# A change to a kernel

A Trainium2 kernel in raw Bass. Each change is traced through the code before it is run; then its result is given, and at the end why.

## The inputs

From the reference program:

~~~python
D_MODEL = 1024
BATCH = 1
SEQ = 1024
DEPTH = 1
PLE_DIM = 256
MIX_WIDTH = D_MODEL
POOL_WIDTH = MIX_WIDTH // 2
POOL_WINDOWS = (2, 4, 8, 16)
N_POOL_GROUPS = len(POOL_WINDOWS)
POOL_GROUP = POOL_WIDTH // N_POOL_GROUPS
HEAD_DIM = 64
ATTN_WIDTH = MIX_WIDTH - POOL_WIDTH
N_Q_HEADS = ATTN_WIDTH // HEAD_DIM
N_KV_HEADS = 2
GQA_GROUP = N_Q_HEADS // N_KV_HEADS
KV_WIDTH = N_KV_HEADS * HEAD_DIM
IN_WIDTH = POOL_WIDTH + ATTN_WIDTH + 2 * KV_WIDTH
WINDOW = 128
BLOCK = 128
D_FF = 4 * D_MODEL
LN_EPS = 1e-5
DEEPNORM_ALPHA = (2 * DEPTH) ** 0.25
DEEPNORM_BETA = (8 * DEPTH) ** -0.25
NEG_INF = -1e30
CHUNK = 64
N_PREV_CHUNKS = 8
BAND = (N_PREV_CHUNKS + 1) * CHUNK
H_A = 8
H_B = 8
W_A = H_A * HEAD_DIM
W_B = H_B * HEAD_DIM
W_MIX = W_A + W_B
W_IN = 3 * W_MIX
REL_CLIP = 128
SB_BLOCK = 128
D_FF_2 = 2816
CONV_WIDTH = 3
N_MOD = 6
EPS = 1e-6
_drawn_inputs = setup_inputs
def setup_inputs(seed=0):
    out = dict(first_inputs(seed))
    for name, value in second_inputs(seed + 1).items():
        if name != "x":
            out[name + "_2"] = value
    return out
def setup_inputs(seed=0):
    import zlib
    import numpy as np
    out = dict(_drawn_inputs(seed))
    spreads = {}
    factors = {'attn_sinks': 8.0, 'ln1_b': 2.676, 'b_ple_gate': 8.0, 'conv_b_2': 5.569}
    for name, (base, spread) in spreads.items():
        noise = np.random.default_rng([zlib.crc32(name.encode()), seed]).standard_normal(out[name].shape)
        drawn = base * np.exp(spread * noise) if base else spread * noise
        out[name] = __import__('jax').numpy.asarray(drawn.astype(out[name].dtype))
    for name, factor in factors.items():
        out[name] = (out[name] * factor).astype(out[name].dtype)
    return out
~~~

## The kernel

This version passes the check below. Parts that the changes do not touch are left out, as marked.

~~~python
import concourse.bass as bass
from concourse import mybir
from contextlib import ExitStack
F32 = mybir.dt.float32
F32R = mybir.dt.float32r
I32 = mybir.dt.int32
ALU = mybir.AluOpType
ACT = mybir.ActivationFunctionType
ds = bass.ds
P = 128
D = 1024
S = 1024
KT = D // P
RT = S // P
HB = 512
# ... lines 16 to 39 left out
def stream_table():
    table, unit, tile, chunk, loads = {}, 0, 0, 0, [0, 0]
    for name, n, units in SEGMENTS:
        rows, at = [], list(loads)
        t = 0
        for c, u in enumerate(units):
# ... lines 46 to 58 left out
SEG = stream_table()
# ... lines 60 to 75 left out
def build(nc, x, p, w_in, w_pool, pool_scale, attn_sinks, w_out, ln1_g, ln1_b, w_ff1, w_ff2,
# ... lines 77 to 83 left out
    with ctx:
        ctx.enter_context(nc.allow_non_contiguous_dma("per-feature vectors go to partitions"))
        def sem(name):
            return ctx.enter_context(nc.semaphore(name))
# ... lines 88 to 119 left out
        def qkv_set(name, q_at, kv_at):
            return dict(
                q=(place(f"q_hi{name}", [P, S], F32R, q_at), place(f"q_lo{name}", [P, S], F32R, q_at + 4 * KB)),
                k=(place(f"k_hi{name}", [P, S], F32R, kv_at), place(f"k_lo{name}", [P, S], F32R, kv_at + 4 * KB)),
# ... lines 124 to 192 left out
        ident_r = small("ident_r", [P, P], F32R)
        drop_r = small("drop_r", [P, P], F32R)
# ... lines 195 to 227 left out
        pd = ctx.enter_context(nc.psum_tensor("pd", [P, 2, 2 * HB], F32))
# ... lines 229 to 274 left out
        oc_hi = sem("oc_hi")
        oc_lo = sem("oc_lo")
        sink_e = sem("sink_e")
        yp_hi = sem("yp_hi")
        yp_lo = sem("yp_lo")
        row_rd = sem("row_rd")
        bias_cp = sem("bias_cp")
        gb_rows = sem("gb_rows")
        cv_done = sem("cv_done")
        silu_done = sem("silu_done")
        g_in = sem("g_in")
        o_done = sem("o_done")
        row_done = sem("row_done")
        stat_in = sem("stat_in")
        std_done = sem("std_done")
        shift_rdy = sem("shift_rdy")
        tp_odd = sem("tp_odd")
        gb_in = sem("gb_in")
        ada_in = [sem("ada_in0"), sem("ada_in1")]
        ada_used = sem("ada_used")
        ada_full = sem("ada_full")
        ada_mm = sem("ada_mm")
        c_ready = sem("c_ready")
        p_in = sem("p_in")
        ple_done = sem("ple_done")
        ple_free = sem("ple_free")
        xt_ready = sem("xt_ready")
        back_mm = sem("back_mm")
        back_cp = sem("back_cp")
        gate_half = sem("gate_half")
        sig_half = sem("sig_half")
        sq_cols_rdy = sem("sq_cols_rdy")
        sq_added = sem("sq_added")
        sq_total = sem("sq_total")
        sq_rows = sem("sq_rows")
        rms_rows = sem("rms_rows")
        rdiag_rdy = sem("rdiag_rdy")
        r_cast = sem("r_cast")
        xs_rdy = sem("xs_rdy")
        mod_f = sem("mod_f")
        mod_hi = sem("mod_hi")
        mod_lo = sem("mod_lo")
        ss_done = sem("ss_done")
        sq_done = sem("sq_done")
        diag_rdy = sem("diag_rdy")
        bc_mm = sem("bc_mm")
        ext_in = sem("ext_in")
        bias_in = sem("bias_in")
        bias_mm = sem("bias_mm")
        bias_rdy = sem("bias_rdy")
        b_s = sem("b_s")
        b_keep = sem("b_keep")
        b_stick = sem("b_stick")
        b_w = sem("b_w")
        b_t = sem("b_t")
        b_wh = sem("b_wh")
        b_ws = sem("b_ws")
        b_pv = sem("b_pv")
        o_cp = sem("o_cp")
        c0_done = sem("c0_done")
        c0_free = sem("c0_free")
        oa_sq = sem("oa_sq")
        ob_sq = sem("ob_sq")
        m2_sum = sem("m2_sum")
        m2_sq = sem("m2_sq")
        m2_rms = sem("m2_rms")
        ob_rms = sem("ob_rms")
        m2_rinv = sem("m2_rinv")
        m2_row = sem("m2_row")
        fin_rdy = sem("fin_rdy")
        stored = [sem("stored0"), sem("stored1")]
        def row_base(name):
            return {"h1": 0, "h2": 8}[name]
        TILE = {n: SEG[n]["tile"] for n in SEG}
        CH = {n: SEG[n]["chunk"] for n in SEG}
        UN = {n: SEG[n]["unit"] for n in SEG}
        T_FF, T_UP = TILE["ffa"], TILE["upa"]
        NC2 = SEG["up"]["n"]
        order = [s_[0] for s_ in SEGMENTS]
        TPJ, n_ = {}, 0
# ... lines 355 to 361 stand in the diff
            hh, qt, c = BSTEPS[z % NB]
            nt = qt - 3 if c else min(qt + 1, 4)
            return z // NB, hh, qt, c, nt, 0 if c else qt + 1 - nt
        def half_of(z):
            pair, hh, qt = stick_step(z)[:3]
            return pair * 4 + qt // 4 * 2 + hh
        def half_ended(z):
            return half_of(z) if 0 <= z < NS and stick_step(z)[2:4] in ((3, 0), (7, 1)) else None
        JOBS1 = [("Q", 0), ("Q", 1)]
        JOBS2 = [("V", 0), ("V", 1), ("Q", 0), ("Q", 1), ("K", 0), ("K", 1), ("T", 0), ("T", 1)]
        NJ1, NJ2, NL2 = len(JOBS1), len(JOBS2), 6
        def job_plan(jobs, before, steps, total):
            work = [(e, kind, half, k) for e, (kind, half) in enumerate(jobs) if kind != "T" for k in range(KT)]
            parts = [[] for _ in range(total)]
            rest = work[before:]
            for g, w in enumerate(rest):
                parts[g * steps // len(rest)].append(w)
            for e, (kind, half) in enumerate(jobs):
                if kind == "T":
                    parts[total - 2 + half].append((e, kind, half, KT - 1))
            return work[:before], parts
        def s_at(W, s):
            return (s % 2) * HB if W * P <= HB else 0
        def ahead(W):
            return 2 if W * P <= HB else 1
        PLAN1 = job_plan(JOBS1, 0, 11, 16)
        N1 = 64
        PLAN_A = job_plan(JOBS2, KT, 14, 16)
        PLAN_B = job_plan(JOBS2, 0, 21, NB)
        ALONE = [("V", 0), ("Q", 0), ("V", 1), ("Q", 1), ("K", 0), ("K", 1), ("T", 0), ("T", 1)]
        def step1(g):
            j, s = g // 16, g % 16
            return j, s // 8, s % 8, min(s % 8, 1) + 1
        def ended(part):
            return [(e, kind, half) for e, kind, half, k in part if k == KT - 1]
        def unit_of(name, i, c):
            seg = SEG[name]
            u, slot, load, t = seg["rows"][c]
            def val(per, base):
                return base if i is None else i * per + base
            if u == "M":
                j = sum(r_[0] == "M" for r_ in seg["rows"][:c])
                hi, lo = mv_hi[:, j % 4, :], mv_lo[:, j % 4, :]
                free = (m_rows, val(8, 8 * CH[name])) if j == 0 else None
                if name == "out2":
                    hi, lo = (w0_hi[:, j, :], w0_lo[:, j, :]) if j < 4 else (w1_hi[:, j - 4, :], w1_lo[:, j - 4, :])
                    free = (c0_done, 16) if j >= 4 else None
            else:
                T = TILE[name] + t
                nk = 10 if name == "gate" else 8
                hi = st_hi[:, T % 2, 0:nk, :].rearrange("p k n -> p (k n)")
                lo = st_lo[:, T % 2, 0:nk, :].rearrange("p k n -> p (k n)")
                free = (tile_done, val(seg["tiles"], T - 1))
                if (name, c) == ("in2a", 1):
                    hi, lo = (w_[:, :, :].rearrange("p k n -> p (k n)") for w_ in (wq_hi, wq_lo))
                    free = None
            return (hi, lo, raw[:, slot, 0:10 * P if name == "gate" else D], free, (raw_in[slot], val(seg["per"][slot], load)),
                    val(seg["units"], UN[name] + c + 1))
        def block_of(name, n):
            return (n + 4) % 8 if name == "m2" else n % 8
        block = ctx.enter_context(nc.Block())
        @block.sync
        def _(sp):
            w_in_t = w_in.rearrange("(k p) n -> p k n", p=P)
            ff1_t = w_ff1.rearrange("(k p) n -> p k n", p=P)
            gate_t = w_ple_gate.rearrange("(k p) n -> p k n", p=P)
            ple_t = w_ple.rearrange("(k p) n -> p k n", p=P)
            in2_t = w_in2.rearrange("(k p) n -> p k n", p=P)
            up_t = w_up.rearrange("(k p) n -> p k n", p=P)
            def raw_k(slot, a, b):
                return raw[:, slot, a * P:b * P].rearrange("p (k n) -> p k n", n=P)
            def room(name, i, c):
                g = UN[name] + c
                if i is None:
                    if g >= 2:
                        sp.wait_ge(w_ready, g - 1)
                else:
                    sp.wait_ge(w_ready, i * SEG[name]["units"] + (g - 1))
            for c, (u, slot, _, _) in enumerate(SEG["in"]["rows"]):
                room("in", None, c)
# ... lines 442 to 459 left out
            for n, ln in enumerate((ln1_g, ln1_b, ln2_g, ln2_b)):
# ... lines 461 to 482 left out
            def ff_units(name, i, i0):
                m, t = 0, 0 if name == "ffa" else 3
                for c, (u, slot, _, _) in enumerate(SEG[name]["rows"]):
# ... lines 486 to 499 left out
            with sp.Fori(0, SEG["gate"]["n"]) as i:
                for c, (u, slot, _, _) in enumerate(SEG["gate"]["rows"]):
# ... lines 502 to 504 left out
            def in2_load(name, base, i, c):
                _, slot, _, _ = SEG[name]["rows"][c]
# ... lines 507 to 519 left out
            for c, (u, slot, _, _) in enumerate(SEG["out2"]["rows"]):
                if c == 4:
                    sp.wait_ge(b_pv, 3 * NB)
# ... lines 523 to 525 left out
            def up_load(name, i, c, base, t, m):
                _, slot, _, _ = SEG[name]["rows"][c]
# ... lines 528 to 555 left out
        def _(pool):
# ... lines 557 to 645 left out
        def _(pe):
            pe.wait_ge(base_consts, 1)
            def passes(out_ap, a_hi, a_lo, b_hi, b_lo, start, stop, check=False):
                pe.matmul(out_ap, a_hi, b_hi, start=start, stop=False, skip_group_check=check)
                pe.matmul(out_ap, a_hi, b_lo, start=False, stop=False, skip_group_check=check)
                return pe.matmul(out_ap, a_lo, b_hi, start=False, stop=stop, skip_group_check=check)
            def transposes(name, src, kts, halves=(0, 1)):
                for half in halves:
                    for n, kt in enumerate(kts):
# ... lines 655 to 680 left out
            def half_tile(name, slot, half, turn=False):
                for n in range(KT):
# ... lines 683 to 686 left out
                    last = passes(pd[:, slot, half * HB:(half + 1) * HB], st_hi[:, slot, k, :], st_lo[:, slot, k, :],
# ... lines 688 to 699 left out
            def tile_mm(slot, halves=None, nk=8):
                for half in range(2):
                    if halves:
                        halves(half)
                    for k in range(nk):
                        last = passes(pd[:, slot, half * HB:(half + 1) * HB], st_hi[:, slot, k, :],
# ... lines 706 to 721 left out
            def row_mm(r, hi, lo, ks, nk, w):
                slot = (r + 1) % 2
                for n in range(2):
                    for j in range(nk):
                        last = passes(pd[:, slot, n * HB:(n + 1) * HB], hi[:, ks + j, r * P:(r + 1) * P],
# ... lines 727 to 739 left out
            for half in range(2):
                for k in range(KT):
# ... lines 742 to 749 left out
                    last = passes(pd[:, 0, half * HB:(half + 1) * HB], st_hi[:, 0, k, :], st_lo[:, 0, k, :],
# ... lines 751 to 753 left out
            def pool_mix(g):
# ... lines 755 to 758 left out
                for half in range(2):
                    last = passes(pt[:, half, :], pwr_hi[:, g, :], pwr_lo[:, g, :],
# ... lines 761 to 769 left out
            def product(bank, slot, half, k):
                return passes(pd[:, 0, bank * HB:(bank + 1) * HB], st_hi[:, slot, k, :], st_lo[:, slot, k, :],
                              actT_hi[:, k, half * HB:(half + 1) * HB], actT_lo[:, k, half * HB:(half + 1) * HB],
                              k == 0, k == KT - 1)
            def jobs1(j, part):
                for e, _, half, k in part:
# ... lines 776 to 783 left out
            def jobs2(i, q, part):
                for e, kind, half, k in part:
# ... lines 786 to 794 left out
                    if kind == "T":
                        for r in range(4):
                            last = pe.transpose(pd[:, 0, half * HB + r * P:half * HB + (r + 1) * P],
# ... lines 798 to 802 left out
            def soft_pair(W, prob, pT_hi, pT_lo, kv, st, i, per, pair, qk_ready, v_ready, before, beside):
                (q_hi, q_lo), (k_hi, k_lo), v = kv["q"], kv["k"], kv["v"]
                def scores(s):
                    hh, qt = s // 8, s % 8
                    n = min(qt, W - 1) + 1
                    k0 = (qt - n + 1) * P
# ... lines 809 to 812 left out
                    b = slice(64 * hh, 64 * hh + 64)
                    for c0 in range(0, n * P, HB):
                        c1 = min(c0 + HB, n * P)
                        last = passes(pd[:, 1, s_at(W, s) + c0:s_at(W, s) + c1], q_hi[b, qt * P:(qt + 1) * P],
                                      q_lo[b, qt * P:(qt + 1) * P], k_hi[b, k0 + c0:k0 + c1],
                                      k_lo[b, k0 + c0:k0 + c1], True, True)
# ... lines 819 to 827 left out
                def outputs(s):
                    hh, qt = s // 8, s % 8
                    n = min(qt, W - 1) + 1
                    if s == 0:
                        v_ready()
                        if st or pair:
                            pe.wait_ge(o_done, i * 2 + pair)
                    if s == 8:
                        pe.wait_ge(o_head, i * 2 + (pair + 1))
                    pe.wait_ge(pt_lo_s, i * per + (st + s + 1))
                    o = pt[:, qt // 4, (qt % 4) * P:(qt % 4 + 1) * P]
                    for j in range(n):
                        kt = qt - n + 1 + j
                        pe.matmul(o.rearrange("p (a b) -> p a b", b=64), pT_hi[:, s % 2, j * P:(j + 1) * P],
                                  v[:, kt, :, hh, :],
                                  start=j == 0, stop=False, skip_group_check=True)
                        last = pe.matmul(o[:, 0:64], pT_lo[:, s % 2, j * P:(j + 1) * P], v[:, kt, 0, hh, :],
                                         start=False, stop=j == n - 1, skip_group_check=True)
# ... lines 846 to 869 left out
            def scores1(g):
                j, hh, qt, n = step1(g)
                (q_hi, q_lo), (k_hi, k_lo) = att1[j % 2]["q"], att1[j % 2]["k"]
                if g >= 2:
                    pe.wait_ge(nm_ready, g - 1)
                if hh == qt == 0:
                    pe.wait_ge(jb_lo, NJ1 * j + 2)
                b, k0 = slice(64 * hh, 64 * hh + 64), (qt + 1 - n) * P
                passes(pd[:, 1, g % 2 * HB:g % 2 * HB + n * P], q_hi[b, qt * P:(qt + 1) * P],
                       q_lo[b, qt * P:(qt + 1) * P], k_hi[b, k0:k0 + n * P],
                       k_lo[b, k0:k0 + n * P], True, True, True).then_inc(s_done, 1)
# ... lines 881 to 889 left out
            def values1(hh, kt, q, n, col, first):
                v = att1[0]["v"]
                return passes(pt[:, q // 4, (q % 4) * P:(q % 4 + n) * P],
# ... lines 893 to 895 left out
            def outputs1(g):
                j, hh, qt, _ = step1(g)
# ... lines 898 to 900 left out
                if qt == 0:
                    return
                if qt in (1, 4) and f:
                    pe.wait_ge(o_evac, 2 * f - (qt == 1))
                pe.wait_ge(pt_lo_s, g + 1)
                kt = qt - 1
# ... lines 907 to 911 left out
                if qt == 7:
# ... lines 913 to 947 left out
            def early_rows(i, ch, name, nk, waits, last_in):
                at = 0 if name in ("ffb", "upb") else i
                for r in (1, 0):
                    waits(r)
                    slot = (r + 1) % 2
                    for n in range(2):
                        for j in range(nk - 1):
                            passes(pd[:, slot, n * HB:(n + 1) * HB], hid_hi[:, j, r * P:(r + 1) * P],
# ... lines 956 to 959 left out
                for r in (0, 1):
                    slot = (r + 1) % 2
                    for n in range(2):
                        done = passes(pd[:, slot, n * HB:(n + 1) * HB], hid_hi[:, j, r * P:(r + 1) * P],
# ... lines 964 to 1005 left out
            def gate_tile(c):
# ... lines 1007 to 1009 left out
                for half in range(2):
                    for k in range(KT):
                        last = passes(pd[:, slot, half * HB:(half + 1) * HB], st_hi[:, slot, k, :],
# ... lines 1013 to 1017 left out
            def ple_tile(c):
# ... lines 1019 to 1022 left out
                for half in range(2):
                    for k in range(2):
                        last = passes(pt[:, at + half, :], st_hi[:, slot, 8 + k, :], st_lo[:, slot, 8 + k, :],
# ... lines 1026 to 1030 left out
                if c:
                    pe.wait_ge(back_cp, c)
                for r in range(RT):
                    last = pe.transpose(pt[:, 2 + r // 4, (r % 4) * P:(r % 4 + 1) * P],
                                        xT[:, c, r * P:(r + 1) * P], ident[:, :])
                last.then_inc(back_mm, 1)
            def square_rows(half):
                pe.wait_ge(sq_total, half + 1)
                for r in range(4):
                    last = pe.matmul(pd[:, 0, half * HB + r:half * HB + r + 1],
                                     sq_sum[:, half * HB + r * P:half * HB + (r + 1) * P], ones[:, 0:1],
                                     start=True, stop=True)
                last.then_inc(sq_rows, 1)
            def spread_rows(half):
                pe.wait_ge(rdiag_rdy, half + 1)
                for r in range(4):
                    last = pe.matmul(pt[:, half, r * P:(r + 1) * P], ones[:, :], rdiag[:, 4 * half + r, :],
                                     start=True, stop=True)
                last.then_inc(r_cast, 1)
            def alone(kind, half, k):
                w = {"V": (st_hi[:, 0], st_lo[:, 0]), "Q": (wq_hi, wq_lo), "K": (st_hi[:, 1], st_lo[:, 1])}[kind]
                c = slice(half * HB, (half + 1) * HB)
                last = passes(pd[:, 1 if kind == "Q" else 0, c], w[0][:, k, :], w[1][:, k, :], actT_hi[:, k, c],
                              actT_lo[:, k, c], k == 0, k == KT - 1, True)
                if k == KT - 1:
                    last.then_inc(jb_done, 1)
            for c in range(KT - 1):
                if c >= 2:
                    gate_tile(c)
                ple_tile(c)
                if c >= 2:
                    back_tile(c - 2)
            ple_tile(7)
            back_tile(5)
            gate_tile(7)
            pe.wait_ge(t_free, TILE["gate"] + 7)
            square_rows(0)
            back_tile(6)
            pe.wait_ge(ple_free, 8)
            spread_rows(0)
            square_rows(1)
            back_tile(7)
            pe.wait_ge(w_ready, UN["in2a"] + 2)
            for half in range(2):
                if half:
                    pe.wait_ge(t_free, TILE["in2a"])
                for k in range(KT):
                    pe.wait_ge(mod_lo, 8 * half + k + 1)
                    alone("V", half, k)
                    alone("Q", half, k)
                    if (half, k) == (0, 1):
                        spread_rows(1)
            pe.wait_ge(w_ready, UN["in2a"] + 3)
            for half in range(2):
                pe.wait_ge(jb_hi, 4 * NJ1 + (3 if half else 1))
                for k in range(KT):
                    alone("K", half, k)
            for half in range(2):
                pe.wait_ge(jb_lo, 4 * NJ1 + 3 + half)
                for r in range(4):
                    last = pe.transpose(pd[:, 0, half * HB + r * P:half * HB + (r + 1) * P],
                                        v_cols[:, (4 * half + r) * P:(4 * half + r + 1) * P], ident[:, :])
                last.then_inc(jb_done, 1)
            def bias_flip(i, pp):
                pe.wait_ge(bias_in, i * 32 + (16 * pp + 16))
                for hh in range(2):
                    if hh:
                        pe.wait_ge(bias_cp, i * 4 + (2 * pp + hh))
                    for c0 in range(0, NA, HB):
                        c1 = min(c0 + HB, NA)
                        last = pe.matmul(pt[:, 2 + c0 // HB, 0:c1 - c0], flip[:, :], bias_up[:, hh, c0:c1],
                                         start=True, stop=True)
                    last.then_inc(bias_mm, 1)
            def split_up_to(i, pp, n):
                pe.wait_ge(jb_lo, i * (2 * NL2) + (4 * NJ1 + NL2 * pp + n))
            with pe.Fori(0, 2) as i:
                for pp in range(2):
                    def before():
                        jobs2(i, pp + 1, PLAN_A[0])
                        bias_flip(i, pp)
# ... lines 1111 to 1131 stand in the diff
                if z >= 2:
                    pe.wait_ge(b_ws, z - 1)
                for j in range(nt):
                    last = pe.transpose(pt[:, 2 + z % 2, j * P:(j + 1) * P], stick[:, z % 3, j * P:(j + 1) * P],
                                        ident[:, :])
                last.then_inc(b_t, 1)
            def outputs3(z):
                pair, hh, qt, c, nt, kt0 = stick_step(z)
                v = att2[pair % 2]["v"]
                if z % NB == 0:
                    pe.wait_ge(jb_lo, 4 * NJ1 + NL2 * (5 + pair))
                    if pair == 0:
                        pe.wait_ge(o_done, 8)
                if qt % 4 == c == 0 and half_of(z) >= 2:
                    pe.wait_ge(o_rows, half_of(z) - 1)
                pe.wait_ge(b_ws, z + 1)
                o = pt[:, hh, (qt % 4) * P:(qt % 4 + 1) * P]
                for j in range(nt):
                    pe.matmul(o.rearrange("p (a b) -> p a b", b=64), wt_hi[:, z % 2, j * P:(j + 1) * P],
                              v[:, kt0 + j, :, hh, :], start=j == c == 0, stop=False, skip_group_check=True)
                    last = pe.matmul(o[:, 0:64], wt_lo[:, z % 2, j * P:(j + 1) * P], v[:, kt0 + j, 0, hh, :],
                                     start=False, stop=j == nt - 1 and (c == 1 or qt < 4), skip_group_check=True)
                last.then_inc(b_pv, 1)
            def spread_gate(n0, bank):
                for n in range(8):
                    last = pe.matmul(bank[:, n * P:(n + 1) * P], ones[:, :], diag[:, n0 + n, :], start=True, stop=True)
                last.then_inc(bc_mm, 1)
            def turn_mixed(b, bank):
                if b < 8:
                    half, src = b // 4, rows2[:, :, b % 4 * P:(b % 4 + 1) * P]
                else:
                    half, src = b // 4 - 2, rows2[:, :, HB + b % 4 * P:HB + (b % 4 + 1) * P]
                for r in range(4):
                    last = pe.transpose(bank[:, r * P:(r + 1) * P], src[:, 4 * half + r, :], ident[:, :])
                last.then_inc(tp_done, 1)
            def first_half_row(n):
                r, h = n // 2, n % 2
                if n == 0:
                    pe.wait_ge(w_ready, UN["out2"] + 4)
                    pe.wait_ge(tp_lo, TPJ["o2"] + 8)
                if n >= 2:
                    pe.wait_ge(c0_free, n - 1)
                for j in range(4):
                    last = passes(pd[:, 0, h * HB:(h + 1) * HB], actT_hi[:, j, r * P:(r + 1) * P],
                                  actT_lo[:, j, r * P:(r + 1) * P], w0_hi[:, j, h * HB:(h + 1) * HB],
                                  w0_lo[:, j, h * HB:(h + 1) * HB], j == 0, j == 3)
                last.then_inc(c0_done, 1)
            def beside3(s):
                if s == 72:
                    pe.wait_ge(jb_lo, 4 * NJ1 + NL2 * 8)
                    pe.wait_ge(diag_rdy, 1)
                    spread_gate(0, pd[:, 0, :])
                elif 73 <= s < 77:
                    for b in range(2 * (s - 73), 2 * (s - 72)):
                        if b < 2:
                            pe.wait_ge(gb_rows, 1)
                        else:
                            pe.wait_ge(tp_lo, TPJ["o2"] + b - 1)
                        turn_mixed(b, pd[:, 0, b % 2 * HB:(b % 2 + 1) * HB])
                elif 77 <= s < 93:
                    first_half_row(s - 77)
                elif 93 <= s < 97:
                    b = s - 85
                    if b == 8:
                        pe.wait_ge(o_rows, 14)
                        pe.wait_ge(c0_free, 16)
                    elif b >= 10:
                        pe.wait_ge(tp_lo, TPJ["o2"] + b - 1)
# ... lines 1200 to 1213 stand in the diff
                row(r, 0, CH["out2"] + 1, actT_hi, actT_lo, 4, 4, (w1_hi, w1_lo))
            pe.sem_inc(m_rows, 8)
            pe.sem_inc(tile_done, 24)
            pe.wait_ge(m_free, 8 * CH["out2"] + 8)
            pe.wait_ge(w_ready, UN["out2"] + 8)
            pe.wait_ge(tp_lo, TPJ["o2"] + 12)
            second_row(0)
            second_row(1)
            pe.wait_ge(o_rows, 16)
            for b in range(12, 16):
                if b >= 14:
                    pe.wait_ge(tp_lo, TPJ["o2"] + b - 1)
                turn_mixed(b, pt[:, 2 + b % 2, :])
            spread_gate(8, pt[:, 0:2, :].rearrange("p a b -> p (a b)"))
            second_row(2)
            second_row(3)
            pe.wait_ge(tp_lo, TPJ["o2"] + 16)
            pe.wait_ge(gb_rows, 2)
            for r in range(4, RT):
                second_row(r)
                early_turns("m2", r)
            def up_chunk(i, name, nh, first, last=False):
                at = 0 if i is None else i
                per = 0 if i is None else 8
                for j in range(2 if name == "ups" else 1, 2 * nh + (not last)):
                    chunk_tile(name, at, j, per, nh, first, 8 * CH[name] - 2 + j if j < 3 else None)
                ready = first + 2 * nh
                if not last:
                    pe.wait_ge(x_used, at * per + ready)
                    pe.wait_ge(w_ready, at * SEG[name]["units"] + (UN[name] + nh))
                    for r in range(RT):
                        if r < 2:
                            pe.wait_ge(t_free, at * per + (ready + r))
                        row(r, at, CH[name], hid_hi, hid_lo, 0, nh, (mv_hi, mv_lo))
                else:
                    def waits(r):
                        pe.wait_ge(t_free, ready - r)
                        pe.wait_ge(m_free, 8 * CH[name] + r - 1)
                        if r:
                            pe.wait_ge(x_used, ready - 2)
                            pe.wait_ge(w_ready, UN[name] + nh)
                    early_rows(0, CH[name], name, nh, waits, lambda: pe.wait_ge(x_used, ready))
                    for r in range(2, RT):
                        row(r, 0, CH[name], hid_hi, hid_lo, 0, nh, (mv_hi, mv_lo))
            first_tiles("m2", UN["upa"], CH["out2"] + 1)
            up_chunk(None, "ups", 2, T_UP)
            with pe.Fori(0, NC2) as i:
                up_chunk(i, "up", 4, T_UP + 4)
            up_chunk(None, "upb", 4, T_UP + 4 + 8 * NC2, True)
        @block.scalar
        def _(act):
            def vec(out_ap, in_ap):
                act.dma_start(out_ap, in_ap).then_inc(vecs, 16)
            def spread(a, off, n):
                return bass.AP(a.tensor, off, [[0, P], [1, n]])
            vec(pw[:, :, :], w_pool.rearrange("g c d -> c g d"))
            vec(pscale[:, :], pool_scale[0].rearrange("(g p) -> p g", p=P))
            vec(sink[:, :], spread(attn_sinks, 0, 8))
            vec(c_col[:, :], c_2[0].rearrange("(k p) -> p k", p=P))
            def tp_plain(name, n, hi_of):
                for b in n:
                    job = TPJ[name] + b
                    act.wait_ge(tp_done, job + 1)
                    act.activation(hi_of(b), pt[:, job % 4, :], ACT.Copy).then_inc(tp_hi, 1)
            def tp_scaled(name, scale_of, bias_of):
                for b in range(16):
                    job = TPJ[name] + b
                    act.wait_ge(tp_done, job + 1)
                    if b >= 2:
                        act.wait_ge(tp_lo, job - 1)
                    kt = b % 8
                    bias = bias_of(kt) if bias_of else 0.0
                    act.activation(evac[:, 0, (b % 2) * HB:(b % 2 + 1) * HB], pt[:, job % 4, :], ACT.Identity,
                                   bias=bias, scale=scale_of(kt)).then_inc(tp_hi, 1)
            def to_actT(nk, k0=0):
                def f(b):
                    half, kt = b // nk, b % nk
                    return actT_hi[:, k0 + kt, half * HB:(half + 1) * HB]
                return f
            def tile_out(i, per, t, buf, func=ACT.Copy, **kw):
                act.wait_ge(tile_done, i * per + (t + 1))
                if not isinstance(i, int) or t + per * i >= 2:
                    act.wait_ge(x_used, i * per + (t - 1))
                act.activation(buf[:, t % 2, :], pd[:, t % 2, :], func, **kw).then_inc(t_free, 1)
# ... lines 1298 to 1307 left out
            def job_hi(i, n, kv, ends, q, q_slot=0):
                for e, kind, half in ends:
                    act.wait_ge(jb_done, i * (2 * NJ2) + (n + e + 1))
                    src = pd[:, q_slot if kind == "Q" else 0, half * HB:(half + 1) * HB]
                    cols = slice(half * HB, (half + 1) * HB)
# ... lines 1313 to 1367 left out
            def parts1(g):
                qt, n = step1(g)[2:]
                f = g // 8
                act.wait_ge(pt_done, g + 1)
                if f:
                    act.wait_ge(ov_done, 7 * (f - 1) + min(qt + 1, 7))
                c0 = (2 * qt + 1 - n) * P
                act.activation(pT1_hi[:, c0:c0 + n * P], pt[:, 2 + g % 2, 0:n * P], ACT.Copy)\
                    .then_inc(pt_hi_s, 1)
            def evac1(f, half):
                j, hh = f // 2, f % 2
                b = slice(64 * hh, 64 * hh + 64)
# ... lines 1380 to 1421 left out
            def weight_hi(name, i, c):
                hi, _, src, free, landed, _ = unit_of(name, i, c)
# ... lines 1424 to 1460 left out
            def gate_sig(c):
# ... lines 1462 to 1464 left out
                act.activation(gate_s[:, c % 2, :], pd[:, c % 2, :], ACT.Sigmoid, bias=b_gate[:, c:c + 1])\
# ... lines 1466 to 1504 left out
            def last_sig(half):
                c = slice(half * HB, (half + 1) * HB)
# ... lines 1507 to 1511 left out
                act.activation(gate_s[:, 1, c], pd[:, 1, c], ACT.Sigmoid, bias=b_gate[:, 7:8]).then_inc(sig_half, 1)
            def last_square(half):
                c = slice(half * HB, (half + 1) * HB)
# ... lines 1515 to 1518 left out
            def last_root(half):
                act.wait_ge(sq_rows, half + 1)
                act.activation(rms[:, 4 * half:4 * half + 4], pd[:, 0, half * HB:half * HB + 4], ACT.Sqrt,
# ... lines 1522 to 1545 left out
            job_hi(0, 4 * NJ1, att2[0], [(e, kind, half) for e, (kind, half) in enumerate(ALONE)], "alone", 1)
# ... lines 1547 to 1559 left out
            def signs(z):
                n = stick_step(z)[4] * P
                x = pd[:, 1, z % 2 * HB:z % 2 * HB + n]
                act.wait_ge(b_s, z + 1)
# ... lines 1564 to 1568 left out
                act.activation(stick[:, z % 3, 0:n], x, ACT.Sigmoid).then_inc(b_stick, 1)
            def turned_hi(z):
                n = stick_step(z)[4] * P
# ... lines 1572 to 1583 left out
            def mix_weight_hi(c):
                hi, _, src, free, landed, _ = unit_of("out2", None, c)
# ... lines 1586 to 1589 left out
            def beside3(s):
# ... lines 1591 to 1595 left out
                if s == 73:
                    act.wait_ge(bc_mm, 1)
                    act.wait_ge(oa_sq, 8)
                    act.activation(mix_gate[:, :], pd[:, 0, :], ACT.Copy).then_inc(gb_rows, 1)
                if 70 <= s < 74:
                    mix_weight_hi(s - 70)
                if 74 <= s < 78:
                    for b in range(2 * (s - 74), 2 * (s - 73)):
                        mixed_hi(b, pd[:, 0, b % 2 * HB:(b % 2 + 1) * HB])
                if 93 <= s < 97:
                    mix_weight_hi(s - 89)
                if 94 <= s < 98:
                    mixed_hi(s - 86, pd[:, 0, s % 2 * HB:(s % 2 + 1) * HB])
            act.wait_ge(o_done, 8)
            for s in range(NS + 6):
                if s < NS:
                    signs(s)
                if 3 <= s < NS + 3:
                    turned_hi(s - 3)
                if 1 <= s <= 3 * NB:
                    job_hi(0, 4 * NJ1 + NJ2 * (5 + (s - 1) // NB), att2[((s - 1) // NB + 1) % 2],
                           ended(PLAN_B[1][(s - 1) % NB]), 5 + (s - 1) // NB)
# ... lines 1618 to 1627 left out
            def ob_root(half):
                c = slice(8 + 4 * half, 12 + 4 * half)
# ... lines 1630 to 1703 left out
        def _(dve):
# ... lines 1705 to 1710 left out
            link(dve.tensor_copy(ident_r[:, :], ident[:, :]))
            link(dve.tensor_copy(drop_r[:, :], drop[:, :]))
# ... lines 1713 to 1720 left out
            def T(t_, nk, k0=0):
                return lambda b: t_[:, k0 + b % nk, (b // nk) * HB:(b // nk + 1) * HB]
# ... lines 1723 to 1751 left out
            def job_lo(i, n, kv, ends, q, q_slot=0):
                for e, kind, half in ends:
# ... lines 1754 to 1756 left out
                    src = pd[:, q_slot if kind == "Q" else 0, half * HB:(half + 1) * HB]
                    cols = slice(half * HB, (half + 1) * HB)
# ... lines 1759 to 1769 left out
            def soft_pair(prob, pT_hi, pT_lo, W, bias_ap, st, sinks, o_out, i, per, jobs):
                def top(s):
# ... lines 1772 to 1776 left out
                    link(dve.tensor_tensor_reduce(out=prob[:, s % 2, 0:n], in0=pd[:, 1, s_at(W, s):s_at(W, s) + n],
# ... lines 1778 to 1792 left out
                def head_out(hh):
                    dve.wait_ge(pv_done, i * per + (st + 8 * hh + 8))
                    c = slice(8 * hh, 8 * hh + 8)
# ... lines 1796 to 1832 left out
            def top1(g):
                j, hh, qt, n = step1(g)
# ... lines 1835 to 1839 left out
                link(dve.tensor_tensor_reduce(out=logit1[:, g % 3, 0:n * P],
                                              in0=pd[:, 1, g % 2 * HB:g % 2 * HB + n * P],
# ... lines 1842 to 1852 left out
            def low1(g):
                qt, n = step1(g)[2:]
                dve.wait_ge(pt_hi_s, g + 1)
                c0 = (2 * qt + 1 - n) * P
# ... lines 1857 to 1872 left out
            def pdr(r):
                return pd[:, (r + 1) % 2, :]
# ... lines 1875 to 1884 left out
            def turned_lo(name, bs):
                for b in bs:
                    job, kt = TPJ[name] + b, b % 8
                    c = slice(b // 8 * HB, (b // 8 + 1) * HB)
# ... lines 1889 to 1931 left out
            def weight_lo(name, i, c):
                hi, lo, src, _, _, n = unit_of(name, i, c)
# ... lines 1934 to 2013 left out
            def last_sum(half):
                c = slice(half * HB, (half + 1) * HB)
# ... lines 2016 to 2020 left out
            def last_square_add(half):
                c = slice(half * HB, (half + 1) * HB)
# ... lines 2023 to 2025 left out
            def row_diag(half):
                c = slice(4 * half, 4 * half + 4)
# ... lines 2028 to 2036 left out
            def mod_rest(n):
                half, k = n // KT, n % KT
                c = slice(half * HB, (half + 1) * HB)
# ... lines 2040 to 2057 left out
            job_lo(0, 4 * NJ1, att2[0], [(e, kind, half) for e, (kind, half) in enumerate(ALONE)], "alone", 1)
# ... lines 2059 to 2074 left out
            def tails(z):
                pair, hh, qt, c, nt, kt0 = stick_step(z)
                f, n, c1 = hh, nt * P, S - (qt + 1 - kt0 - nt) * P
# ... lines 2078 to 2082 left out
                dve.wait_ge(b_stick, z + 1)
                dve.tensor_tensor(w, w, tail[:, f % 2, c1 - n + 1:c1 + 1], ALU.mult).then_inc(b_w, 1)
            def turned_lo3(z):
                n = stick_step(z)[4] * P
# ... lines 2087 to 2089 left out
            def inverse_roots(out_, sums_, width):
# ... lines 2091 to 2094 left out
                for _ in range(3):
# ... lines 2096 to 2099 left out
            def mixed_lo(b, bank):
                job, half, kt = TPJ["o2"] + b, b // 4 % 2, b // 8 * 4 + b % 4
                c = slice(half * HB, (half + 1) * HB)
# ... lines 2103 to 2105 left out
            def mix_weight_lo(c):
                hi, lo, src, _, _, n = unit_of("out2", None, c)
# ... lines 2108 to 2110 left out
            def first_half_sum(n):
                r, h = n // 2, n % 2
                c = slice(h * HB, (h + 1) * HB)
# ... lines 2114 to 2116 left out
                dve.scalar_tensor_tensor(out=half_gated[:, h, :], in0=pd[:, 0, c], scalar=rsq_a[:, r:r + 1],
# ... lines 2118 to 2120 left out
            def beside3(s):
# ... lines 2122 to 2131 left out
                if 74 <= s < 78:
                    for b in range(2 * (s - 74), 2 * (s - 73)):
                        mixed_lo(b, pd[:, 0, b % 2 * HB:(b % 2 + 1) * HB])
# ... lines 2135 to 2140 left out
                if 94 <= s < 98:
                    mixed_lo(s - 86, pd[:, 0, s % 2 * HB:(s % 2 + 1) * HB])
            link(dve.memset(tail[:, :, S:S + 1], 1.0))
            for s in range(NS + 7):
                if 1 <= s <= NS:
                    tails(s - 1)
                if 3 <= s < NS + 3:
                    turned_lo3(s - 3)
                if 1 <= s <= 3 * NB:
                    job_lo(0, 4 * NJ1 + NJ2 * (5 + (s - 1) // NB), att2[((s - 1) // NB + 1) % 2],
                           ended(PLAN_B[1][(s - 1) % NB]), 5 + (s - 1) // NB)
# ... lines 2152 to 2177 left out
            def m2_low(bs):
                for b in bs:
                    job, kt = TPJ["m2"] + b, block_of("m2", b)
                    c = slice(b // 8 * HB, (b // 8 + 1) * HB)
# ... lines 2182 to 2290 left out
~~~

## The check

Each version is built for the chip and then run in the instruction-level simulator with its race detector on. The run must end, and the outputs must be finite and agree with the reference within bounds. A version can fail by a data race, a semaphore race, a deadlock, NaN or inf, wrong values, a read of memory that it has not written, or a refusal by the build. The simulator fills memory that was never written with NaN and refuses most reads of bytes that still belong to an earlier tile.

## Change 1, to the kernel above

~~~diff
--- before.py
+++ after.py
@@ -355,7 +355,7 @@
         for name, k in (("x", 16), ("h1", 16), ("h2", 16), ("p", 4), ("o2", 16), ("m2", 16)):
             TPJ[name] = n_
             n_ += k
-        BSTEPS = [(hh, qt, c) for qt in range(8) for hh in range(2) for c in range(1 + (qt > 3))]
+        BSTEPS = [(hh, qt, c) for qt in range(8) for c in range(1 + (qt > 3)) for hh in range(2)]
         NB = len(BSTEPS)
         NS = 4 * NB
         def stick_step(z):
@@ -1111,21 +1111,26 @@
                     soft_pair(WA, prob2, pT2_hi, pT2_lo, att2[pp], 64 + 16 * pp, i, 32, 4 + pp,
                               lambda: split_up_to(i, pp, 4), lambda: split_up_to(i, pp, 6),
                               before, lambda s: jobs2(i, pp + 1, PLAN_A[1][s]))
-            def scores3(z):
-                pair, hh, qt, c, nt, kt0 = stick_step(z)
+            def scores3(z0):
+                pair, _, qt, c, nt, kt0 = stick_step(z0)
                 (q_hi, q_lo), (k_hi, k_lo) = att2[pair % 2]["q"], att2[pair % 2]["k"]
-                if z >= 2:
-                    pe.wait_ge(b_stick, z - 1)
-                if z % NB == 0:
+                if z0:
+                    pe.wait_ge(b_stick, z0)
+                if z0 % NB == 0:
                     pe.wait_ge(jb_lo, 4 * NJ1 + NL2 * (4 + pair) + 4)
-                b, k0 = slice(64 * hh, 64 * hh + 64), kt0 * P
-                o = pd[:, 1, z % 2 * HB:z % 2 * HB + nt * P]
-                last = passes(o, q_hi[b, qt * P:(qt + 1) * P], q_lo[b, qt * P:(qt + 1) * P],
-                              k_hi[b, k0:k0 + nt * P], k_lo[b, k0:k0 + nt * P], True, c == 1, True)
+                k0 = kt0 * P
+                o = [pd[:, 1, hh * HB:hh * HB + nt * P] for hh in range(2)]
+                for n, (q, k) in enumerate(((q_hi, k_hi), (q_hi, k_lo), (q_lo, k_hi))):
+                    for hh in range(2):
+                        b = slice(64 * hh, 64 * hh + 64)
+                        last = pe.matmul(o[hh], q[b, qt * P:(qt + 1) * P], k[b, k0:k0 + nt * P], start=n == 0,
+                                         stop=n == 2 and c == 1, skip_group_check=True)
+                        if n == 2 and c == 1:
+                            last.then_inc(b_s, 1)
                 if c == 0:
-                    last = pe.matmul(o[:, (nt - 1) * P:nt * P], ident_r[:, :], drop_r[:, :], start=False, stop=True,
-                                     skip_group_check=True)
-                last.then_inc(b_s, 1)
+                    for hh in range(2):
+                        pe.matmul(o[hh][:, (nt - 1) * P:nt * P], ident_r[:, :], drop_r[:, :], start=False, stop=True,
+                                  skip_group_check=True).then_inc(b_s, 1)
             def turn3(z):
                 nt = stick_step(z)[4]
                 pe.wait_ge(b_w, z + 1)
@@ -1200,14 +1205,14 @@
                     turn_mixed(b, pd[:, 0, b % 2 * HB:(b % 2 + 1) * HB])
             scores3(0)
             for s in range(NS + 4):
-                if s + 1 < NS:
-                    scores3(s + 1)
                 if s >= 4:
                     outputs3(s - 4)
                 if s < 3 * NB:
                     jobs2(0, 5 + s // NB, PLAN_B[1][s % NB])
                 else:
                     beside3(s)
+                if s and s % 2 == 0 and s < NS:
+                    scores3(s)
                 if 2 <= s < NS + 2:
                     turn3(s - 2)
             def second_row(r):
~~~

### Trace

1. Hunks in the diff's order.
 - `BSTEPS`: the loops over `c` and `hh` swap. This alters the z → (hh, qt, c) map used by PE, ACT and DVE through `stick_step`, and so the order on `tail[:, hh]`, `pt[:, hh]` and `o_rows`.
 - `scores3`: one call now issues steps z0 and z0+1 (hh 0 and 1) into the two banks of `pd[:, 1]`, with passes interleaved by hh. Its wait becomes `b_stick >= z0`. `b_s` is incremented once per hh.
 - PE main loop: `scores3(s + 1)`, formerly first in each trip, becomes `scores3(s)` on even s. It now stands after `outputs3(s - 4)` and after `jobs2` or `beside3(s)`.

2. The new map. For qt 0..3 there are 2 steps each, and for qt 4..7 there are 4 each, so NB = 8 + 16 = 24 and NS = 96. Order: z=0 (0,0,0), z=1 (1,0,0), ..., z=8 (0,4,0), z=9 (1,4,0), z=10 (0,4,1), z=11 (1,4,1), ..., z=22 (0,7,1), z=23 (1,7,1). Each even z0 and its successor share pair, qt and c, and hh = z % 2. `hh * HB` therefore equals the readers' `z % 2 * HB` in `signs`. That closes the addressing.

3. Do the interleaved score groups corrupt each other's bits? Each hh has its own 2 KiB bank: `hh * HB` is 512 fp32 further on, and nt ≤ 4 gives at most 512 columns. The Trainium skill (PSUM) says that a first matmul clears bits only in its own bank over the quadrants it writes. `start=n == 0` occurs once per bank. For c = 0 the `drop_r` matmul follows with `start=False, stop=True`, and it increments `b_s`. For c = 1 the n == 2 pass stops and increments. There is one increment per step, in z order. The operands start at partitions 0 and 64, hence different row groups, and write different banks, so no two row tiles write one bank at once. Closed.

4. Is each bank free when rewritten? `pe.wait_ge(b_stick, z0)` means signs 0..z0-1 are complete, which covers both banks' previous users z0-2 and z0-1. At z0=2 it needs b_stick 2. `signs` increments `b_stick` on its Sigmoid out of `x`. Closed by that wait.

5. Output accumulation. `start=j == c == 0` is true for j = 0 and c = 0 only. On bank `pt[:, 0]`, z=8 starts and z=10 adds. z=9 starts in `pt[:, 1]`, another bank, so it does not clear the first. The half starts wait `o_rows >= half_of(z) - 1`: z=8 is half 2 and waits 1, z=9 is half 3 and waits 2. Halves still end in order: z=6, 7, 22, 23. Values are preserved.

6. The tails. `tail[:, f % 2, ...]` with f = hh gives each head its own buffer. For z=8, c1 = 1024. For z=10, kt0 = 0 and nt = 1, so c1 = 1024 - 4·128 = 512, continuing from what z=8 left. z=9 touches the other buffer. The scan itself is left out, but the ranges agree with a continuation. No fault is visible.

7. The moved call changes which scores exist when PE blocks. Before, at trip s, scores through s+1 had been issued before `outputs3` and `beside3`. Now, at an even trip, only scores through s-1 exist at that point; `scores3(s)` comes last but for `turn3`. ACT starts its trip s with `signs(s)`, which has `act.wait_ge(b_s, z + 1)`. Question: does anything PE waits for before `scores3(s)` come from ACT's trip s or later?

8. `outputs3(s-4)` waits `b_ws >= s-3`, from `turned_lo3(s-4)` in DVE trip s-1. That trip first runs `tails(s-2)`, which needs b_stick s-1. ACT's `turned_hi(s-4)` stands in its trip s-1 after `signs(s-1)`, and scores s-1 exist. This is tight but closes. The wait at z=8 (PE s=12) for `o_rows >= 1` depends on evacuation lines that are left out. If ACT's part stood in its trip 12, it would follow `signs(12)` and block; this stays open.

9. Projection jobs in PLAN_B. There are 48 units, with part = g·21 // 48. V0 ends in part 3, V1 in 6, Q0 in 10, Q1 in 13, K0 in 17 and K1 in 20. T0 and T1 go to parts 22 and 23 by `parts[total - 2 + half]`. At s=24, `scores3(24)` waits for the fourth low result of that pass, K1, ended in part 20 and drained around trip 21. That closes. `outputs3(24)` needs all six, at PE s=28, after T1's drain in trip 24. `scores3(24)`, issued in PE trip 24, releases `signs(24)` first. Closed.

10. The first `beside3`, s = 72 = 3·NB. PE trip 72 runs `outputs3(68)`, then `beside3(72)`, whose first line is `pe.wait_ge(jb_lo, 4 * NJ1 + NL2 * 8)`. Lows come in eight passes: the ALONE pass, four in the `Fori(0, 2)` with two pp each, and three of PLAN_B. NL2·8 is therefore the very last low of the last pass, T1. PE issued T1 in trip 71, part 23.

11. Who drains T1? ACT runs `job_hi` under `if 1 <= s <= 3 * NB`, with parts `(s - 1) % NB`. Part 23 of the last pass is handled at s = 72. In that trip `signs(72)` comes first, and `act.wait_ge(b_s, 73)` must pass. DVE's matching `job_lo` is also in its trip 72, after `tails(71)` and `turned_lo3(69)`, both satisfiable.

12. The value of `b_s`: each step adds one, and the last call before the wait is `scores3(70)` in trip 70, steps 70 and 71, so `b_s` stops at 72. Step 72's scores come from `if s and s % 2 == 0 and s < NS: scores3(s)`, after `beside3(72)`. The circle is: PE waits for T1's low; T1's low follows T1's high; the high stands behind `signs(72)` on ACT; `signs(72)` waits for `b_s` 73; the increment stands behind PE's wait. In the earlier code `scores3(72)` went out in trip 71 and `scores3(73)` at the head of trip 72, so ACT could pass.

13. Is the link from low to high certain? The body of `job_lo` around its waits is left out. The names and the hi/lo split point to a low part formed as source minus the rounded high part, which needs ACT's `job_hi` result. Both engines receive the same `ended(...)` list, and T is among the six lows counted by NL2. Skipping that wait would be a race in the passing code, so the link is an inference, but a strong one.

14. The Trainium skill (PSUM) describes the ScalarE queue as strict FIFO, so ACT's `job_hi` cannot overtake the blocked `signs(72)`. No schedule avoids the circle. The suspicion of step 8 would give the same class of failure earlier.

15. Weighing. Bank use, accumulation bits, step map and tails hold. The moved `scores3` makes PE wait at trip 72 for work that ACT reaches only after scores PE has not issued. The forecast is a hang at or before that trip, on every schedule given the low-after-high link, before any output comparison.

Verdict before the run: it deadlocks (chance of passing: 5 in 100).

### Result

The version deadlocked.

~~~text
DeadlockException: Deadlock detected!
simulate(): machine quiescent with 9 timeline(s) still parked — deadlock:
  Core 0: PE waits for DVE, DVE waits for ACT, ACT waits for PE.
  The program has branches, so an instruction said to be still to come may never run.
  Core 0: PE is stuck at I-6106 (EventSemaphore, just before kernel.py:1155): o_rows (Sem113) is 0 and must be >= 1. DVE I-15220 (TensorTensor, kernel.py:2162) would add 1, but comes 1 instruction after I-15218, where DVE is stuck; 15 more instructions would add to it.
  Core 0: DVE is stuck at I-15218 (TensorTensor, kernel.py:2093): b_wh (Sem207) is 9 and must be >= 10. ACT I-11647 (Activation, kernel.py:1580) would add 1, but comes 4 instructions after I-11641, where ACT is stuck; 86 more instructions would add to it.
  Core 0: ACT is stuck at I-11641 (EventSemaphore, just before kernel.py:1571): b_s (Sem202) is 12 and must be >= 13. PE I-6128 (Matmult, kernel.py:1132) would add 1, but comes 21 instructions after I-6106, where PE is stuck; 83 more instructions would add to it.
  Core 0: PL is stuck at I-937 (TensorTensor, kernel.py:595): jb_done (Sem114) is 51 and must be >= 52. PE I-6148 (Matmult, kernel.py:651) would add 1, but comes 39 instructions after I-6106, where PE is stuck; 20 more instructions would add to it.
  Core 0: SP is stuck at I-16976 (FusedRegOps, j
~~~

## Trying a fix

Step 8 suspected this and step 12 gives its later form: PE's `o_rows` 0 of 1, DVE's `b_wh` 9 of 10 and ACT's `b_s` 12 of 13 are trip 12. `scores3(s)` must precede `outputs3` and `beside3`, at the trip's head, which cures both places.

~~~diff
--- before.py
+++ after.py
@@ -1206,4 +1206,6 @@
             scores3(0)
             for s in range(NS + 4):
+                if s and s % 2 == 0 and s < NS:
+                    scores3(s)
                 if s >= 4:
                     outputs3(s - 4)
@@ -1212,6 +1214,4 @@
                 else:
                     beside3(s)
-                if s and s % 2 == 0 and s < NS:
-                    scores3(s)
                 if 2 <= s < NS + 2:
                     turn3(s - 2)
~~~

At even s, `scores3(s)` waits only for `signs(s - 1)`, whose scores went out two trips earlier. The pair then lets ACT pass `signs(s)` while PE waits, at trips 12, 13 and 72 alike. Odd trips hold one step less in hand than before; trip 13's `o_rows` 2 is the tightest. The new head order in left-out `tails` and evacuation lines remains the main risk. Chance of passing: 83 in 100.

The patched version passed the check.

The run confirms that both hunks together clear the deadlock at trip 12 and that none stops trip 72 (not run on a chip). The patch cures it: the pairing stays, but the late placement of `scores3(s)` is given up. "waits only for `signs(s - 1)`" is false: at s = 24, 48 and 72, `z0 % NB == 0` adds a `jb_lo` wait. That trip 13 is "the tightest" guesses at left-out evacuation lines.

## Why change 1 failed

The rule comes from the code and the message: the scores of step z have to be issued before any PE wait that can be satisfied only after ACT's `signs(z)`. Before the change, `scores3(12)` went out in trip 11 and `scores3(13)` at the head of trip 12, ahead of `outputs3(8)`. A chip would hang too: the semaphore circle is in the program, and the Trainium skill (Debugging Trainium Hangs) names unsatisfiable waits as a hang cause.

The trace in hindsight. The forecast of a deadlock came true, by the right mechanism but at an earlier place than the one worked out. Steps 7 and 12 identify the misplaced `scores3`; step 15 names the wait at trip 72, and only its "at or before" covers the run, which stopped in trip 12. Step 8 had this exact wait and called it open; the message settles it, since the `o_rows` increment stands behind DVE's wait for `b_wh`, which ACT raises only after `signs(12)`. The trip-72 circle was not reached, and step 13's low-after-high link for the jobs stays unproven. Step 11's "both satisfiable" is false for `turned_lo3(69)`: as the message shows for `b_wh` 10 in trip 12, it waits for ACT's `turned_hi(69)`, which stands behind `signs(72)`. DVE would therefore stop before T1's `job_lo`, and the circle at trip 72 closes without that link. The patched version has no such circle, since `scores3(72)` goes out ahead of `beside3(72)`.

To carry over. When a software-pipelined issue moves later in a loop trip, list every wait now standing before it and follow each through the other engines' trip order, including the first group-reuse wait, to see whether it needs the result not yet issued.
